# A change to a kernel

A Trainium2 kernel in Tile for eight cores. Each change is traced through the code before it is run; then its result is given, and at the end why.

## The inputs

From the reference program:

~~~python
D_MODEL = 1024
BATCH = 1
SEQ = 1024
DEPTH = 1
MIX_WIDTH = D_MODEL
SGU_WIDTH = MIX_WIDTH // 2
SGU_GROUPS = 8
SGU_GROUP_DIM = SGU_WIDTH // SGU_GROUPS
CHUNK = 128
DIFF_WIDTH = MIX_WIDTH - SGU_WIDTH
DIFF_HEADS = 4
DIFF_HEAD_DIM = DIFF_WIDTH // (2 * DIFF_HEADS)
DIFF_V_DIM = 2 * DIFF_HEAD_DIM
Q_BLOCK = 128
REL_BUCKETS = 32
REL_MAX_DIST = 128
PEER_HEADS = 8
PEER_N_KEYS = 128
PEER_EXPERTS = PEER_N_KEYS * PEER_N_KEYS
PEER_TOPK = 16
PEER_KEY_DIM = 256
PEER_HALF = PEER_KEY_DIM // 2
PEER_TOKEN_BLOCK = 128
IN_COLS = 2 * SGU_WIDTH + 3 * DIFF_WIDTH
N_ADA = 6
EPS = 1e-6
kernel_name = "hybrid_sgu_diffattn_peer_block"
_drawn_inputs = setup_float32
def setup_float32(seed: int = 0) -> dict:
    key = jax.random.key(0)
    ks = jax.random.split(key, 20)
    f32 = jnp.float32
    D = D_MODEL
    nrm = lambda k, shape, s: jax.random.normal(k, shape, f32) * s
    return {
        "x": nrm(ks[0], (BATCH, SEQ, D), 1.0),
        "c": nrm(ks[1], (BATCH, D), 1.0),
        "w_ada": nrm(ks[2], (DEPTH, D, N_ADA * D), 0.5 * D ** -0.5),
        "b_ada": nrm(ks[3], (DEPTH, N_ADA * D), 0.01),
        "norm_g": 1.0 + nrm(ks[4], (DEPTH, 4, D), 0.05),
        "w_in": nrm(ks[5], (DEPTH, D, IN_COLS), D ** -0.5),
        "sgu_ln_g": 1.0 + nrm(ks[6], (DEPTH, SGU_WIDTH), 0.05),
        "sgu_ln_b": nrm(ks[7], (DEPTH, SGU_WIDTH), 0.01),
        "sgu_w": nrm(ks[8], (DEPTH, SGU_GROUPS, CHUNK, CHUNK), CHUNK ** -0.5),
        "sgu_b": 1.0 + nrm(ks[9], (DEPTH, SGU_GROUPS, CHUNK), 0.1),
        "diff_lambda": nrm(ks[10], (DEPTH, 4, DIFF_HEAD_DIM), 0.1),
        "diff_subln_g": 1.0 + nrm(ks[11], (DEPTH, DIFF_V_DIM), 0.05),
        "rel_bias": nrm(ks[12], (REL_BUCKETS, DIFF_HEADS), 0.5),
        "w_out": nrm(ks[13], (DEPTH, MIX_WIDTH, D), MIX_WIDTH ** -0.5),
        "peer_w_query": nrm(ks[14], (DEPTH, D, PEER_HEADS * PEER_KEY_DIM), D ** -0.5),
        "peer_sub_keys": nrm(ks[15], (DEPTH, PEER_HEADS, 2, PEER_N_KEYS, PEER_HALF), PEER_HALF ** -0.5),
        "peer_u": nrm(ks[16], (DEPTH, PEER_EXPERTS, D), D ** -0.5),
        "peer_v": nrm(ks[17], (DEPTH, PEER_EXPERTS, D), D ** -0.5),
    }
def setup_float32(seed=0):
    import zlib
    import numpy as np
    out = dict(_drawn_inputs(seed))
    spreads = {}
    factors = {'sgu_ln_b': 5.417}
    for name, (base, spread) in spreads.items():
        noise = np.random.default_rng([zlib.crc32(name.encode()), seed]).standard_normal(out[name].shape)
        drawn = base * np.exp(spread * noise) if base else spread * noise
        out[name] = __import__('jax').numpy.asarray(drawn.astype(out[name].dtype))
    for name, factor in factors.items():
        out[name] = (out[name] * factor).astype(out[name].dtype)
    return out
def setup_inputs():
    return {k: jnp.asarray(v).astype(jnp.bfloat16) for k, v in setup_float32(0).items()}
~~~

## The kernel

This version passes the check below.

~~~python
import math
import numpy as np
import concourse.bass as bass
from concourse import mybir
F32 = mybir.dt.float32
F16 = mybir.dt.float16
BF16 = mybir.dt.bfloat16
U16 = mybir.dt.uint16
ALU = mybir.AluOpType
ACT = mybir.ActivationFunctionType
AX = mybir.AxisListType
ALL = ("core_a", "core_b", "hbm")
GROUPS = [list(range(8))]
EPS = 1e-6
MASKED = -60000.0
def input_shard_spec():
    return {
        "x": (None, ALL, None),
        "peer_u": (None, ALL, None),
        "peer_v": (None, ALL, None),
    }
def _bucket_onehot():
    n = np.maximum(np.arange(-1023, 1024), 0)
    nf = np.maximum(n, 1).astype(np.float32)
    large = 16 + (np.log(nf / np.float32(16)) / np.float32(math.log(8.0)) * np.float32(16)).astype(np.int32)
    b = np.where(n < 16, n, np.minimum(large, 31))
    e = np.zeros((33, 2048), np.float16)
    for i in range(2047):
        d = 1023 - i
        if d >= 0:
            e[b[d + 1023], i] = 1.0
        else:
            e[32, i] = 1.0
    return e
def kernel(tc, ins, outs):
    with tc.manual_schedule():
        _body(tc, ins, outs)
def _body(tc, ins, outs):
    nc = tc.nc
    V, S, P, PE, SY = nc.vector, nc.scalar, nc.gpsimd, nc.tensor, nc.sync
    pid = SY.partition_id()
    x_d = ins["x"][0]
    wada_d = ins["w_ada"][0]
    win_d = ins["w_in"][0]
    wout_d = ins["w_out"][0]
    wq_d = ins["peer_w_query"][0]
    sk_d = ins["peer_sub_keys"][0]
    u_d = ins["peer_u"][0]
    v_d = ins["peer_v"][0]
    out_d = outs[0][0]
    eye = np.eye(128, dtype=np.float16)
    c_eye = nc.inline_tensor(eye, name="c_eye")
    c_anti = nc.inline_tensor(np.ascontiguousarray(eye[::-1]), name="c_anti")
    c_bkt = nc.inline_tensor(_bucket_onehot(), name="c_bkt")
    c_tri = nc.inline_tensor(np.triu(np.ones((128, 128), np.float16)), name="c_tri")
    c_ind = nc.inline_tensor(np.kron(np.eye(8), np.ones((1, 64))).astype(np.float16), name="c_ind")
    lr_d = nc.dram_tensor("lr_scratch", [4, 1152], F16)
    gr_d = nc.dram_tensor("gr_scratch", [16, 128], F16)
    pool = tc.alloc_tile_pool(name="main", bufs=1)
    placed = []
    reserved = {}
    def T(shape, dt, name, a=0, b=99):
        size = 2 if dt in (F16, BF16, U16) else 4
        for n in shape[1:]:
            size *= n
        off = place(name, (size + 63) // 64 * 64, a, b)
        return pool.tile(shape, dt, name=name, tag=name, offset=off)
    def place(name, size, a, b):
        if name in reserved:
            return reserved[name]
        off = 0
        for o, e in sorted((o, o + z) for o, z, f, l in placed if f <= b and a <= l):
            if off + size <= o:
                break
            off = max(off, e)
        assert off + size <= 207 * 1024, (name, off, size)
        placed.append((off, size, a, b))
        return off
    K = 1024
    for n, z, f, l in (
        ("UT", 32 * K, 1, 9), ("wq", 32 * K, 3, 6), ("vsb", 32 * K, 7, 11), ("act", 32 * K, 6, 11), ("win", 24 * K, 0, 2), ("wing", 16 * K, 1, 3),
        ("grecv0", 8 * K, 8, 11), ("grecv1", 8 * K, 8, 11), ("grecv2", 8 * K, 8, 11), ("grecv3", 8 * K, 8, 11),
        ("h2all0", 8 * K, 5, 9), ("h2all1", 8 * K, 5, 9), ("gsend0", 8 * K, 8, 8), ("gsend1", 8 * K, 8, 8),
        ("oa0", 4 * K, 8, 8), ("oa1", 4 * K, 8, 8), ("ob0", 4 * K, 8, 8), ("ob1", 4 * K, 8, 8),
        ("grow", 4 * K, 0, 99), ("x1", 4 * K, 0, 99), ("junk", 2 * K, 0, 99), ("iot", 4 * K, 5, 8),
        ("wout", 16 * K, 0, 4), ("kall", 8 * K, 1, 3), ("vall", 8 * K, 1, 3),
    ):
        reserved[n] = place(n, z, f, l)
    ps = tc.alloc_tile_pool(name="ps", bufs=4, space=bass.MemoryType.PSUM)
    ps2 = tc.alloc_tile_pool(name="ps2", bufs=2, space=bass.MemoryType.PSUM)
    def bank(dt=F32, shape=(128, 512)):
        return ps.tile(list(shape), dt, name="bank", tag="bank")
    def bank2():
        return ps2.tile([128, 1024], F32, name="bank2", tag="bank2")
    warm = T([128, 8], F32, "warm", 0, 0)
    P.memset(warm[:], 0.0)
    smA = T([64, 128], BF16, "smA", 0, 0)
    P.memset(smA[:], 0.0)
    smB = T([64, 128], BF16, "smB", 0, 0)
    P.memset(smB[:], 0.0)
    rbx = T([33, 4], BF16, "rbx", 0, 2)
    P.memset(rbx[:], MASKED)
    mhalf = T([128, 8], F32, "mhalf")
    P.memset(mhalf[:], -0.5)
    ident = T([128, 128], F16, "ident")
    S.dma_start(out=ident[:], in_=c_eye[:])
    bada_v = ins["b_ada"][0].rearrange("(a b) -> a b", b=128)
    wada_v = wada_d.rearrange("(k p) n -> p k n", p=128)
    win_v = win_d.rearrange("(k p) n -> p k n", p=128)
    S.dma_start(out=smA[0:8, :], in_=ins["c"][0].rearrange("(a b) -> a b", b=128))
    wadaA = T([128, 8, 256], BF16, "wadaA", 0, 0)
    SY.dma_start(out=wadaA[:], in_=wada_v[:, :, bass.ds(pid * 256, 256)])
    SY.dma_start(out=smA[8:10, :], in_=bada_v[bass.ds(pid * 2, 2), :])
    xb = T([128, 1024], BF16, "xb", 0, 4)
    S.dma_start(out=xb[:], in_=x_d)
    S.dma_start(out=rbx[0:32, :], in_=ins["rel_bias"][:, :])
    ewin = T([33, 1152], F16, "ewin", 0, 2)
    SY.dma_start(out=ewin[:], in_=c_bkt[:, bass.ds((7 - pid) * 128, 1152)])
    P.dma_start(out=smB[8:40, :], in_=ins["norm_g"][0].rearrange("n (a b) -> (n a) b", b=128))
    P.dma_start(out=smB[46:47, :], in_=ins["diff_subln_g"][0:1, :])
    SY.dma_start(out=smB[42:46, :], in_=bada_v[bass.ds(pid * 4 + 16, 4), :])
    win = T([128, 8, 1536], BF16, "win", 0, 2)
    SY.dma_start(out=win[:, :, 512:1024], in_=win_v[:, :, 1536:2048])
    lamb = T([128, 256], BF16, "lamb", 0, 2)
    P.dma_start(out=lamb[:], in_=ins["diff_lambda"].rearrange("o a b -> o (a b)").broadcast_to([128, 256]))
    anti = T([128, 128], F16, "anti", 0, 3)
    P.dma_start(out=anti[:], in_=c_anti[:])
    sgub = T([8, 128], BF16, "sgub", 0, 3)
    P.dma_start(out=sgub[:], in_=ins["sgu_b"][0])
    ind8 = T([8, 512], F16, "ind8", 0, 3)
    P.dma_start(out=ind8[:], in_=c_ind[:])
    S.activation(warm[:], warm[:], ACT.Tanh)
    identb = T([128, 128], BF16, "identb")
    V.tensor_copy(identb[:], ident[:])
    junk = T([128, 1024], BF16, "junk")
    st = T([128, 16], F32, "st")
    def rstd_of(out, ms, w=1):
        P.tensor_scalar(out, ms, EPS, None, ALU.add)
        P.tensor_tensor(out, out, mhalf[:, 0:w], ALU.pow)
    tp = bank(BF16, (128, 1024))
    PE.transpose(tp[:, 0:64], smA[:], identb[0:64, 0:64])
    smt = T([128, 64], F32, "smt")
    cT = T([128, 16], F32, "cT", 0, 0)
    V.tensor_copy(cT[:], tp[:, 0:16])
    th = T([128, 8], F32, "th", 0, 0)
    S.activation(th[:], tp[:, 0:8], ACT.Tanh, scale=0.5)
    V.tensor_scalar(cT[:, 0:8], cT[:, 0:8], 0.5, None, ALU.mult)
    scT = T([128, 8], F16, "scT", 0, 4)
    V.scalar_tensor_tensor(scT[:], th[:], 1.0, cT[:, 0:8], ALU.add, ALU.mult)
    S.activation(junk[:], xb[:], ACT.Square, scale=1.0 / 32, accum_out=st[:, 0:1])
    def modulation(wa, n, name, bias, mark=None):
        mps = bank()
        for j in range(n):
            for k in range(8):
                PE.matmul(mps[:, j:j + 1], wa[:, k, j * 128:(j + 1) * 128], scT[:, k:k + 1], start=(k == 0), stop=(k == 7))
        mine = T([128, n], F32, name + "_mine", 0, 4)
        V.tensor_tensor(mine[:], mps[:, 0:n], bias, ALU.add)
        if mark is not None:
            V.tensor_copy(mark, mine[0:1, 0:2])
        every = T([128, 8, n], F32, name)
        with tc.collective(replica_groups=GROUPS, shared_outs=[every[:]], sems=1) as cc:
            inc = cc.remote_dma_broadcast_einops(every[:], mine[:], remote_sem=cc.sems[0], repeat="R p f -> S p R f")
            cc.wait_inc(cc.sems[0], inc, acquire=[every[:]])
        return every[:].rearrange("p r f -> p (r f)")
    def warmup(n):
        wb = bank()
        for _ in range(n):
            PE.matmul(wb[:], identb[:], xb[:, 0:512], start=True, stop=True)
    modA = modulation(wadaA, 2, "modA", cT[:, 8:10], win[0:1, 0, 1024:1026])
    SY.dma_start(out=win[:, :, 1024:1536], in_=win_v[:, :, 2048:2560])
    rbh = T([33, 4], F16, "rbh", 2, 2)
    V.tensor_copy(rbh[:], rbx[:])
    lrs = T([4, 1152], F16, "lrs", 2, 2)
    lb = [bank(), bank(), bank()]
    for j in range(3):
        PE.matmul(lb[j][0:4, 0:384], rbh[:], ewin[:, j * 384:j * 384 + 384], start=True, stop=True)
    V.tensor_copy(lrs[:, 0:384], lb[0][0:4, 0:384])
    S.copy(lrs[:, 384:768], lb[1][0:4, 0:384])
    V.tensor_copy(lrs[:, 768:1152], lb[2][0:4, 0:384])
    S.dma_start(out=lr_d[:, :], in_=lrs[:])
    S.dma_start(out=win[:, :, 0:512], in_=win_v[:, :, 1024:1536])
    tpb = bank(BF16, (128, 1024))
    PE.transpose(tpb[:, 0:64], smB[:], identb[0:64, 0:64])
    V.tensor_copy(smt[:], tpb[:, 0:64])
    ngT = smt[:, 8:40]
    rstd_of(st[:, 1:2], st[:, 0:1])
    dgx = T([128, 128], F16, "dgx", 0, 5)
    V.tensor_scalar(dgx[:], ident[:], st[:, 1:2], None, ALU.mult)
    tpx = [bank(), bank()]
    for k in range(8):
        PE.matmul(tpx[k // 4][:, k % 4 * 128:k % 4 * 128 + 128], xb[:, k * 128:(k + 1) * 128], dgx[:], start=True, stop=True)
    hk = T([128, 4, 1024], F16, "hk", 2, 3)
    SY.dma_start(out=hk[:], in_=bass.AP(lr_d, 0, [[1, 128], [1152, 4], [1, 1024]]))
    warmup(4)
    def scale_T(src, dst, a, b):
        for i in range(4):
            sl = slice(i * 128, i * 128 + 128)
            V.tensor_scalar(dst[0][:, i, :], src[0][:, sl], a[:, i:i + 1], b[:, i:i + 1], ALU.mult, ALU.add)
            S.activation(dst[1][:, i, :], src[1][:, sl], ACT.Identity, bias=b[:, 4 + i:5 + i], scale=a[:, 4 + i:5 + i])
    a1c = T([128, 8], F32, "a1c", 0, 1)
    V.scalar_tensor_tensor(a1c[:], modA[:, 8:16], 1.0, ngT[:, 0:8], ALU.add, ALU.mult)
    hT = [T([128, 4, 128], F16, f"hT{i}", 1, 3) for i in range(2)]
    scale_T(tpx, hT, a1c, modA[:, 0:8])
    qT = T([128, 2, 4, 128], F16, "qT", 1, 3)
    P.memset(qT[:], 0.0)
    kT = T([128, 512], F16, "kT", 1, 3)
    kb = bank()
    for h in range(4):
        for k in range(8):
            PE.matmul(kb[:, h * 128:(h + 1) * 128], win[:, k, 512 + h * 128:640 + h * 128], hT[k // 4][:, k % 4, :], start=(k == 0), stop=(k == 7))
    S.copy(kT[:], kb[:])
    vv = T([128, 512], F16, "vv", 1, 3)
    vb = bank()
    for k in range(8):
        PE.matmul(vb[:], hT[k // 4][:, k % 4, :], win[:, k, 1024:1536], start=(k == 0), stop=(k == 7))
    V.tensor_copy(vv[:], vb[:])
    lsum = T([128, 4], F32, "lsum", 2, 2)
    ljunk = T([128, 128], F32, "ljunk", 2, 2)
    for i in range(2):
        V.tensor_tensor(ljunk[:, 0:64], lamb[:, i * 128:i * 128 + 64], lamb[:, i * 128 + 64:i * 128 + 128], ALU.mult)
        V.tensor_reduce(lsum[:, i:i + 1], ljunk[:, 0:64], AX.X, ALU.add)
    S.activation(lsum[:, 2:4], lsum[:, 0:2], ACT.Exp)
    nlam = T([128, 1], F32, "nlam")
    V.scalar_tensor_tensor(nlam[:], lsum[:, 3:4], -0.2, lsum[:, 2:3], ALU.add, ALU.subtract)
    subg = T([128, 1], F32, "subg", 0, 4)
    V.tensor_scalar(subg[:], smt[:, 46:47], 0.8, None, ALU.mult)
    kall = T([128, 8, 512], F16, "kall", 1, 3)
    vall = T([128, 8, 512], F16, "vall", 1, 3)
    with tc.collective(replica_groups=GROUPS, shared_outs=[kall[:], vall[:]], sems=2) as cc:
        inc = cc.remote_dma_broadcast_einops(kall[:], kT[:], remote_sem=cc.sems[0], repeat="R p f -> S p R f")
        inc2 = cc.remote_dma_broadcast_einops(vall[:], vv[:], remote_sem=cc.sems[1], repeat="R p f -> S p R f")
        cc.wait_inc(cc.sems[0], inc, acquire=[kall[:]])
        cc.wait_inc(cc.sems[1], inc2, acquire=[vall[:]])
    qb = bank()
    for h in range(4):
        for k in range(8):
            PE.matmul(qb[:, h * 128:(h + 1) * 128], win[:, k, h * 128:128 + h * 128], hT[k // 4][:, k % 4, :], start=(k == 0), stop=(k == 7))
    for c in range(2):
        hp = slice(c * 64, c * 64 + 64)
        V.tensor_scalar(qT[hp, c], qb[hp, :].rearrange("p (h t) -> p h t", h=4), 0.125, None, ALU.mult)
    warmup(12)
    sguw = T([128, 8, 128], BF16, "sguw", 1, 3)
    tri = T([128, 128], F16, "tri", 1, 3)
    lnb = T([128, 2, 512], BF16, "lnb", 1, 3)
    wadaB = T([128, 8, 512], BF16, "wadaB", 1, 4)
    wout = T([128, 8, 1024], BF16, "wout", 0, 4)
    sk = T([128, 16, 128], BF16, "sk", 1, 6)
    uns = [T([128, 1024], BF16, f"un{i}", 3 if i < 4 else 5, 7) for i in range(8)]
    wq = T([128, 8, 2048], BF16, "wq", 3, 6)
    wq_v = wq_d.rearrange("(k p) n -> p k n", p=128)
    UT = T([128, 8, 2048], BF16, "UT", 1, 9)
    def load_u(et):
        SY.dma_start(out=uns[et % 8][:], in_=u_d[et * 128:(et + 1) * 128, :])
    def load_wq(n):
        SY.dma_start(out=wq[:, :, n * 512:(n + 1) * 512], in_=wq_v[:, :, n * 512:(n + 1) * 512])
    wing = T([128, 8, 1024], BF16, "wing", 1, 3)
    P.tensor_copy(wadaB[0:1, 0, 0:8], kall[0:1, 0, 0:8])
    SY.dma_start(out=wadaB[:], in_=wada_v[:, :, bass.ds(pid * 512 + 2048, 512)])
    SY.dma_start(out=wing[:], in_=win_v[:, :, 0:1024])
    SY.dma_start(out=sguw[:], in_=ins["sgu_w"][0].rearrange("g t s -> t g s"))
    SY.dma_start(out=tri[:], in_=c_tri[:])
    SY.dma_start(out=lnb[:, 0, :], in_=ins["sgu_ln_g"][0:1, :].broadcast_to([128, 512]))
    SY.dma_start(out=lnb[:, 1, :], in_=ins["sgu_ln_b"][0:1, :].broadcast_to([128, 512]))
    def later_loads():
        SY.dma_start(out=wout[:], in_=wout_d.rearrange("(k p) n -> p k n", p=128))
        SY.dma_start(out=sk[:], in_=sk_d.rearrange("h c n k -> (h c n) k").rearrange("(p j) k -> p j k", p=128))
        load_wq(0)
        for et in range(4):
            load_u(et)
        for n in range(1, 4):
            load_wq(n)
    def transpose_u(et, eng):
        tpu = bank(BF16, (128, 1024))
        un = uns[et % 8]
        for k in range(8):
            PE.transpose(tpu[:, k * 128:(k + 1) * 128], un[:, k * 128:(k + 1) * 128], identb[:])
        (V.tensor_copy if eng == "v" else S.copy)(UT[:, :, et * 128:(et + 1) * 128], tpu[:].rearrange("p (k e) -> p k e", k=8))
        if et < 8:
            load_u(et + 8)
    vg = T([128, 512], F32, "vg", 2, 3)
    ug = T([128, 512], F16, "ug", 2, 3)
    bs = T([128, 8], F32, "bs", 2, 3)
    vn = T([128, 512], F32, "vn", 2, 3)
    vln = T([128, 512], F16, "vln", 2, 3)
    wsT = T([128, 8, 128], F16, "wsT", 2, 3)
    ab = T([128, 1024], F16, "ab", 2, 4)
    abT = T([128, 8, 128], F16, "abT", 3, 4)
    zb = {}
    def sgu_in(i):
        if i == 0:
            zb[0] = bank2()
        c0 = (512, 0)[i]
        for k in range(8):
            PE.matmul(zb[0][:, i * 512:i * 512 + 512], hT[k // 4][:, k % 4, :], wing[:, k, c0:c0 + 512], start=(k == 0), stop=(k == 7))
        S.activation((vg, ug)[i][:], zb[0][:, i * 512:i * 512 + 512], ACT.Gelu_apprx_tanh)
    def sgu_norm():
        V.bn_stats(bs[:, 0:6], vg[:])
        V.bn_aggr(st[:, 2:4], bs[:, 0:6])
        rstd_of(st[:, 4:5], st[:, 3:4])
        V.scalar_tensor_tensor(vn[:], vg[:], st[:, 2:3], lnb[:, 0, :], ALU.subtract, ALU.mult)
    def sgu_norm2():
        V.scalar_tensor_tensor(vln[:], vn[:], st[:, 4:5], lnb[:, 1, :], ALU.mult, ALU.add)
    def sgu_w():
        tps = bank(BF16, (128, 1024))
        for g in range(8):
            PE.transpose(tps[:, g * 128:(g + 1) * 128], sguw[:, g, :], identb[:])
        V.tensor_tensor(wsT[:], tps[:].rearrange("p (g t) -> p g t", g=8), tri[:].unsqueeze(1).broadcast_to([128, 8, 128]), ALU.mult)
    def sgu_mix():
        mx = bank()
        PE.matmul(mx[:], sgub[:], ind8[:], start=True, stop=False)
        for g in range(8):
            PE.matmul(mx[:, g * 64:(g + 1) * 64], wsT[:, g, :], vln[:, g * 64:(g + 1) * 64], start=False, stop=(g == 7))
        V.tensor_tensor(ab[:, 0:512], mx[:], ug[:], ALU.mult)
    def sgu_T():
        tpg = bank(F16, (128, 1024))
        for k in range(4):
            PE.transpose(tpg[:, k * 128:(k + 1) * 128], ab[:, k * 128:(k + 1) * 128], ident[:])
        S.copy(abT[:, 0:4, :], tpg[:, 0:512].rearrange("p (k t) -> p k t", k=4))
    pp = [T([128, 1024], F16, f"pp{i}", 3, 3) for i in range(6)]
    dd = [T([128, 128], F16, f"dd{i}", 3, 3) for i in range(6)]
    aa = [T([128, 512], F16, f"aa{i}", 3, 3) for i in range(4)]
    nms = [T([128, 4], F32, f"nm{i}", 3, 3) for i in range(8)]
    so = T([128, 8], F32, "so", 3, 3)
    lbs = {}
    def logits(u):
        h, c = u // 2, u % 2
        lb2 = lbs[u] = bank2()
        for hf in range(2):
            sl = slice(hf * 512, hf * 512 + 512)
            PE.matmul(lb2[:, sl], anti[:], hk[:, h, sl], start=True, stop=False)
            PE.matmul(
                lb2[:, sl], qT[:, c, h, :], kall[:, hf * 4:hf * 4 + 4, h * 128:(h + 1) * 128],
                start=False, stop=True,
            )
        V.tensor_reduce(nms[u][:, 0:1], lb2[:], AX.X, ALU.max, negate=True)
        S.activation(pp[u % 6][:], lb2[:], ACT.Exp, bias=nms[u][:, 0:1], accum_out=nms[u][:, 1:2])
    def diag(u):
        nm, d = nms[u], dd[u % 6]
        V.reciprocal(nm[:, 2:3], nm[:, 1:2])
        if u % 2 == 0:
            V.tensor_scalar(d[:], ident[:], nm[:, 2:3], None, ALU.mult)
        else:
            V.tensor_scalar(d[:], ident[:], nm[:, 2:3], nlam[:, 0:1], ALU.mult, ALU.mult)
    obs_ = {}
    def combine(h, hf):
        at = bank()
        for b in range(4):
            j = hf * 4 + b
            for c in range(2):
                u = 2 * h + c
                PE.matmul(at[:, b * 128:(b + 1) * 128], pp[u % 6][:, j * 128:(j + 1) * 128], dd[u % 6][:], start=(c == 0), stop=(c == 1))
        ats = aa[(2 * h + hf) % 4]
        S.copy(ats[:], at[:])
    def pv(h):
        if h == 0:
            obs_[0] = bank()
        ob = obs_[0]
        for j in range(8):
            src = aa[(2 * h + j // 4) % 4]
            PE.matmul(
                ob[:, h * 128:(h + 1) * 128], src[:, (j % 4) * 128:(j % 4 + 1) * 128],
                vall[:, j, h * 128:(h + 1) * 128], start=(j == 0), stop=(j == 7),
            )
        S.activation(junk[:, h * 128:(h + 1) * 128], ob[:, h * 128:(h + 1) * 128], ACT.Square, scale=128.0 ** -0.5, accum_out=so[:, h:h + 1])
        rstd_of(so[:, 4 + h:5 + h], so[:, h:h + 1])
    def norm_head(h):
        V.tensor_scalar(ab[:, 512 + h * 128:640 + h * 128], obs_[0][:, h * 128:(h + 1) * 128], so[:, 4 + h:5 + h], None, ALU.mult)
    tpa = {}
    def head_T(h):
        if h == 0:
            tpa[0] = bank(F16, (128, 1024))
        k = 4 + h
        PE.transpose(tpa[0][:, k * 128:(k + 1) * 128], ab[:, k * 128:(k + 1) * 128], ident[:])
        S.activation(abT[:, k, :], tpa[0][:, k * 128:(k + 1) * 128], ACT.Copy, scale=subg[:, 0:1])
    skT = T([128, 16, 128], BF16, "skT", 1, 6)
    def keys_T(q):
        tpk = bank(BF16, (128, 1024))
        for k in range(8):
            PE.transpose(tpk[:, k * 128:(k + 1) * 128], sk[:, q * 8 + k, :], identb[:])
        V.tensor_copy(
            skT[:].rearrange("k c (m j) -> k j (c m)", j=16)[:, q * 8:q * 8 + 8],
            tpk[:].rearrange("p (j n) -> p j n", j=8))
    ones16 = T([128, 128], F16, "ones16", 3, 6)
    P.memset(ones16[:], 1.0)
    grow = T([128, 2, 1024], F16, "grow")
    gd = [T([128, 8, 128], F16, "gd0", 3, 4), T([128, 8, 128], F16, "gd1", 5, 6)]
    def gate_rows(i):
        for hf in range(2):
            gp = bank()
            PE.matmul(gp[:], ones16[:], gd[i][:, hf * 4:hf * 4 + 4, :], start=True, stop=True)
            S.copy(grow[:, i, hf * 512:hf * 512 + 512], gp[:])
    def combine_pair(h):
        combine(h, 0)
        combine(h, 1)
    def ymm(yb, ks, first, last):
        for k in ks:
            for n in range(2):
                PE.matmul(yb[n][:, 0:512], abT[:, k, :], wout[:, k, n * 512:(n + 1) * 512], start=(k == first), stop=(k == last))
    logits(0)
    logits(1)
    logits(2)
    modB = modulation(wadaB, 4, "modB", smt[:, 42:46], wout[0:1, 0, 0:2])
    later_loads()
    diag(0)
    logits(3)
    diag(1)
    logits(4)
    combine_pair(0)
    diag(2)
    logits(5)
    diag(3)
    pv(0)
    sgu_w()
    logits(6)
    combine_pair(1)
    diag(4)
    norm_head(0)
    logits(7)
    diag(5)
    pv(1)
    combine_pair(2)
    diag(6)
    diag(7)
    norm_head(1)
    sgu_in(0)
    sgu_norm()
    combine_pair(3)
    pv(2)
    sgu_in(1)
    head_T(0)
    head_T(1)
    pv(3)
    transpose_u(0, "v")
    a2c = T([128, 8], F32, "a2c", 3, 6)
    V.scalar_tensor_tensor(a2c[:], modB[:, 16:24], 1.0, ngT[:, 16:24], ALU.add, ALU.mult)
    gcol = T([128, 16], F16, "gcol", 3, 6)
    V.tensor_tensor(gcol[:, 0:8], modB[:, 0:8], ngT[:, 8:16], ALU.mult)
    V.tensor_tensor(gcol[:, 8:16], modB[:, 24:32], ngT[:, 24:32], ALU.mult)
    P.tensor_tensor(gd[0][:], ident[:].unsqueeze(1).broadcast_to([128, 8, 128]), gcol[:, 0:8].unsqueeze(2).broadcast_to([128, 8, 128]), ALU.mult)
    sgu_norm2()
    norm_head(2)
    sgu_mix()
    head_T(2)
    norm_head(3)
    sgu_T()
    gate_rows(0)
    head_T(3)
    yb = [bank2(), bank2()]
    ymm(yb, (4, 5, 6, 0, 1, 2, 3, 7), 4, 7)
    keys_T(0)
    yg = T([128, 1024], F32, "yg", 4, 4)
    x1 = T([128, 1024], F32, "x1")
    x1h = T([128, 1024], F16, "x1h", 4, 5)
    halves = [slice(0, 512), slice(512, 1024)]
    for n in range(2):
        S.activation(junk[:, halves[n]], yb[n][:, 0:512], ACT.Square, scale=1.0 / 32, accum_out=st[:, 5 + n:6 + n])
    for n in (1, 0):
        V.tensor_tensor(yg[:, halves[n]], yb[n][:, 0:512], grow[:, 0, halves[n]], ALU.mult)
    P.tensor_tensor(st[:, 6:7], st[:, 5:6], st[:, 6:7], ALU.add)
    rstd_of(st[:, 6:7], st[:, 6:7])
    transpose_u(1, "s")
    for n in range(2):
        sl = slice(n * 512, n * 512 + 512)
        V.scalar_tensor_tensor(x1[:, sl], yg[:, sl], st[:, 6:7], xb[:, sl], ALU.mult, ALU.add)
        S.activation(junk[:, sl], x1[:, sl], ACT.Square, scale=1.0 / 32, accum_out=st[:, 7 + n:8 + n])
    P.tensor_tensor(st[:, 7:8], st[:, 7:8], st[:, 8:9], ALU.add)
    rstd_of(st[:, 9:10], st[:, 7:8])
    V.tensor_copy(x1h[:], x1[:])
    keys_T(1)
    warmup(12)
    V.tensor_scalar(dgx[:], ident[:], st[:, 9:10], None, ALU.mult)
    tp2 = [bank(), bank()]
    for k in range(8):
        PE.matmul(tp2[k // 4][:, k % 4 * 128:k % 4 * 128 + 128], x1h[:, k * 128:(k + 1) * 128], dgx[:], start=True, stop=True)
    h2T = [T([128, 4, 128], F16, f"h2T{i}", 5, 6) for i in range(2)]
    scale_T(tp2, h2T, a2c, modB[:, 8:16])
    h2all = [T([128, 8, 512], F16, f"h2all{i}", 5, 9) for i in range(2)]
    with tc.collective(replica_groups=GROUPS, shared_outs=[t[:] for t in h2all], sems=2) as cc:
        incs = [
            cc.remote_dma_broadcast_einops(h2all[i][:], h2T[i][:].rearrange("p k t -> p (k t)"), remote_sem=cc.sems[i], repeat="R p f -> S p R f")
            for i in range(2)
        ]
        for i in range(2):
            cc.wait_inc(cc.sems[i], incs[i], acquire=[h2all[i][:]])
    TC = 16
    iot = T([128, 128, TC], F16, "iot", 5, 8)
    P.iota(iot[:], [[1, 128], [0, TC]], base=0, channel_multiplier=0, allow_small_or_imprecise_dtypes=True)
    iot16 = T([128, 16, 128], F16, "iot16", 5, 7)
    P.iota(iot16[:], [[1, 16], [0, 128]], base=0, channel_multiplier=0, allow_small_or_imprecise_dtypes=True)
    P.tensor_copy(uns[4][0:1, 0:8], h2T[0][0:1, 0, 0:8])
    for et in range(4, 8):
        load_u(et)
    qqT = T([128, 16, 128], F16, "qqT", 6, 6)
    sc = T([128, 16, 128], F32, "sc", 6, 7)
    qps = {}
    def query(q):
        qp = qps[q] = bank2()
        for i in range(4):
            hc = q * 4 + i
            for k in range(8):
                PE.matmul(qp[:, i * 128:(i + 1) * 128], wq[:, k, hc * 128:(hc + 1) * 128], h2T[k // 4][:, k % 4, :], start=(k == 0), stop=(k == 7))
        S.copy(qqT[:, q * 4:q * 4 + 4, :], qp[:, 0:512].rearrange("p (i t) -> p i t", i=4))
    def score(q):
        qp = qps[q]
        for i in range(4):
            hc = q * 4 + i
            PE.matmul(qp[:, 512 + i * 128:640 + i * 128], qqT[:, hc, :], skT[:, hc, :], start=True, stop=True)
        S.copy(sc[:, q * 4:q * 4 + 4, :], qp[:, 512:1024].rearrange("p (i t) -> p i t", i=4))
    P.tensor_tensor(gd[1][:], ident[:].unsqueeze(1).broadcast_to([128, 8, 128]), gcol[:, 8:16].unsqueeze(2).broadcast_to([128, 8, 128]), ALU.mult)
    query(0)
    transpose_u(2, "s")
    for q in range(4):
        if q < 3:
            query(q + 1)
        score(q)
    gate_rows(1)
    for et in range(3, 4):
        transpose_u(et, "s")
    act = T([128, 16, 4, 8, 32], BF16, "act", 6, 11)
    def unit(n):
        hh, et = n // 16, n % 16
        ub_ = bank()
        for k in range(8):
            PE.matmul(
                ub_[:], UT[:, k, et * 128:(et + 1) * 128],
                h2all[k // 4][:, :, k % 4 * 128 + hh * 64:k % 4 * 128 + hh * 64 + 64],
                start=(k == 0), stop=(k == 7),
            )
        S.activation(
            act[:, et, hh * 2:hh * 2 + 2].rearrange("p c r t -> p r c t"),
            ub_[:].rearrange("p (r c t) -> p r c t", r=8, c=2), ACT.Gelu_apprx_tanh,
        )
    def experts(lo, hi):
        for n in range(lo, hi):
            if 4 <= n + 1 < 16:
                transpose_u(n + 1, "s")
            unit(n)
    vsb = T([128, 16, 1024], BF16, "vsb", 7, 11)
    experts(0, 8)
    SY.dma_start(out=vsb[:], in_=v_d.rearrange("(t p) d -> p t d", p=128))
    experts(8, 11)
    NEG = -3.0e38
    s16 = T([128, 16, 16], F32, "s16", 6, 7)
    i16 = T([128, 16, 16], U16, "i16", 6, 7)
    srs = [T([128, 128], F32, f"sr{i}", 6, 7) for i in range(4)]
    def top16(vals, idxs, srcs, work):
        n = range(len(srcs))
        for i in n:
            V.max(vals[i][:, 0:8], srcs[i])
        for i in n:
            V.max_index(idxs[i][:, 0:8], vals[i][:, 0:8], srcs[i])
        for i in n:
            V.match_replace(work[i], vals[i][:, 0:8], srcs[i], NEG)
        for i in n:
            V.max(vals[i][:, 8:16], work[i])
        for i in n:
            V.max_index(idxs[i][:, 8:16], vals[i][:, 8:16], work[i])
    for hc in range(0, 16, 2):
        two = (hc, hc + 1)
        top16([s16[:, i] for i in two], [i16[:, i] for i in two], [sc[:, i, :] for i in two], [srs[i % 4][:] for i in two])
    i16f = T([128, 16, 16], F16, "i16f", 7, 7)
    V.tensor_copy(i16f[:], i16[:])
    s16v = s16[:].rearrange("p (h c) k -> p h c k", c=2)
    cand = T([128, 8, 112], F32, "cand", 7, 7)
    cA = cand[:, :, 0:64].rearrange("p h (a b) -> p h a b", a=4)
    cB = cand[:, :, 64:112].rearrange("p h (a b) -> p h a b", b=4)
    V.tensor_tensor(cA, s16v[:, :, 0, 0:4].unsqueeze(3).broadcast_to([128, 8, 4, 16]), s16v[:, :, 1, :].unsqueeze(2).broadcast_to([128, 8, 4, 16]), ALU.add)
    V.tensor_tensor(cB, s16v[:, :, 0, 4:16].unsqueeze(3).broadcast_to([128, 8, 12, 4]), s16v[:, :, 1, 0:4].unsqueeze(2).broadcast_to([128, 8, 12, 4]), ALU.add)
    t16 = T([128, 8, 16], F32, "t16", 7, 7)
    pos = T([128, 8, 16], U16, "pos", 7, 7)
    crs = [T([128, 112], F32, f"cr{i}", 7, 7) for i in range(4)]
    for h in range(0, 8, 2):
        two = (h, h + 1)
        top16([t16[:, i] for i in two], [pos[:, i] for i in two], [cand[:, i, :] for i in two], [crs[i % 4][:] for i in two])
    ge = T([128, 8, 16], F32, "ge", 7, 7)
    V.tensor_tensor(ge[:], t16[:], t16[:, :, 0:1].broadcast_to([128, 8, 16]), ALU.subtract)
    S.activation(ge[:], ge[:], ACT.Exp)
    experts(11, 14)
    pu = pos[:].rearrange("p h k -> p (h k)")
    dec = {n: T([128, 128], U16, n, 7, 7) for n in ("a1", "a2", "s4", "s2")}
    dcf = {n: T([128, 128], F16, n, 7, 7) for n in ("lt", "m1", "m2", "n1", "n2", "ra", "rb")}
    a1, a2, s4, s2 = (dec[n][:] for n in ("a1", "a2", "s4", "s2"))
    lt, m1, m2, n1, n2, ra, rb = (dcf[n][:] for n in ("lt", "m1", "m2", "n1", "n2", "ra", "rb"))
    V.tensor_scalar(a1, pu, 15, None, ALU.bitwise_and)
    V.tensor_scalar(a2, pu, 3, None, ALU.bitwise_and)
    V.tensor_scalar(s4, pu, 4, None, ALU.logical_shift_right)
    V.tensor_scalar(s2, pu, 2, None, ALU.logical_shift_right)
    V.tensor_scalar(lt, pu, 64.0, None, ALU.is_lt)
    V.tensor_tensor(m1, s4, s2, ALU.subtract)
    V.tensor_tensor(n1, a1, a2, ALU.subtract)
    V.scalar_tensor_tensor(m2, m1, 12.0, lt, ALU.add, ALU.mult)
    V.tensor_tensor(n2, n1, lt, ALU.mult)
    V.scalar_tensor_tensor(ra, s2, -12.0, m2, ALU.add, ALU.add)
    V.tensor_tensor(rb, n2, a2, ALU.add)
    i16v = i16f[:].rearrange("p (h c) k -> p h c k", c=2)
    isel = T([128, 2, 128], F16, "isel", 7, 7)
    eqs = [T([128, 16, 128], F16, f"eq{ci}", 7, 7) for ci in range(2)]
    for ci, src in ((0, ra), (1, rb)):
        V.tensor_tensor(eqs[ci][:], src.unsqueeze(1).broadcast_to([128, 16, 128]), iot16[:], ALU.is_equal)
    for ci, eng in ((0, P), (1, V)):
        e4 = eqs[ci][:].rearrange("p j (h k) -> p j h k", h=8)
        keys = i16v[:, :, ci, :].rearrange("p h j -> p j h").unsqueeze(3).broadcast_to([128, 16, 8, 16])
        eng.tensor_tensor(e4, e4, keys, ALU.mult)
    gs = T([128, 8], F32, "gs", 7, 7)
    V.tensor_reduce(gs[:], ge[:], AX.X, ALU.add)
    V.reciprocal(gs[:], gs[:])
    gate = T([128, 128], F16, "gate", 7, 7)
    V.tensor_tensor(gate[:].rearrange("p (h k) -> p h k", h=8), ge[:], gs[:].unsqueeze(2).broadcast_to([128, 8, 16]), ALU.mult)
    for ci in (1, 0):
        e = eqs[ci]
        for w in (8, 4, 2):
            V.tensor_tensor(e[:, 0:w], e[:, 0:w], e[:, w:2 * w], ALU.add)
        V.tensor_tensor(isel[:, ci, :], e[:, 0], e[:, 1], ALU.add)
    tpi = bank(F16, (128, 1024))
    PE.transpose(tpi[:, 0:128], isel[:, 0, :], ident[:])
    PE.transpose(tpi[:, 128:256], isel[:, 1, :], ident[:])
    PE.transpose(tpi[:, 256:384], gate[:], ident[:])
    pT = T([128, 3, 128], F16, "pT", 7, 8)
    V.tensor_copy(pT[:], tpi[:, 0:384].rearrange("p (a t) -> p a t", a=3))
    grecv = [T([128, 8, 16, 32], F16, f"grecv{i}", 8, 11) for i in range(4)]
    gsend = [T([128, 8, 16, 32], F16, f"gsend{i}", 8, 8) for i in range(2)]
    oas = [T([128, 128, TC], F16, f"oa{i}", 8, 8) for i in range(2)]
    obs = [T([128, 128, TC], F16, f"ob{i}", 8, 8) for i in range(2)]
    def gates(j):
        pc, tcn = j // 2, j % 2
        gsn = gsend[pc % 2]
        t0 = j * TC
        oa, obb = oas[tcn], obs[tcn]
        V.tensor_tensor(oa[:], pT[:, 0, t0:t0 + TC].unsqueeze(1).broadcast_to([128, 128, TC]), iot[:], ALU.is_equal)
        V.tensor_tensor(obb[:], pT[:, 1, t0:t0 + TC].unsqueeze(1).broadcast_to([128, 128, TC]), iot[:], ALU.is_equal)
        V.tensor_tensor(obb[:], pT[:, 2, t0:t0 + TC].unsqueeze(1).broadcast_to([128, 128, TC]), obb[:], ALU.mult)
        for q in range(2):
            gbk = bank2()
            for i in range(8):
                PE.matmul(gbk[:, i * 128:(i + 1) * 128], obb[:, :, q * 8 + i], oa[:, :, q * 8 + i], start=True, stop=True)
            tl = tcn * TC + q * 8
            S.copy(
                gsn[:, :, :, tl:tl + 8].rearrange("p r i t -> p (r i) t"),
                gbk[:].rearrange("p (t i) -> p i t", t=8),
            )
        if tcn == 1:
            with tc.collective(replica_groups=GROUPS, shared_outs=[grecv[pc][:]], sems=1) as cc:
                inc = cc.remote_dma_broadcast_einops(
                    grecv[pc][:].rearrange("p r i t -> p r (i t)"), gsn[:].rearrange("p r i t -> p r (i t)"),
                    remote_sem=cc.sems[0], rearrange="R p S f -> S p R f")
                cc.wait_inc(cc.sems[0], inc, acquire=[grecv[pc][:]])
    after = {15 + 3 * j // 2: j for j in range(8)}
    for n in range(14, 32):
        experts(n, n + 1)
        if n in after:
            gates(after[n])
    for pc in range(4):
        for e in range(0, 16, 8):
            V.tensor_tensor(act[:, e:e + 8, pc], act[:, e:e + 8, pc], grecv[pc][:].rearrange("p r i t -> p i r t")[:, e:e + 8], ALU.mult)
    yT = T([128, 8, 128], BF16, "yT", 10, 12)
    P.memset(yT[:], 0.0)
    cuts = [(0, 0, 8), (1, 0, 8), (2, 0, 8), (3, 0, 6), (3, 6, 8)]
    ysend = [T([128, 8, 32 * (c[2] - c[1])], BF16, f"ysend{i}", 10, 12) for i, c in enumerate(cuts)]
    yrecv = [T([128, 8, 32 * (c[2] - c[1])], BF16, f"yrecv{i}", 10, 12) for i, c in enumerate(cuts)]
    yg2 = T([128, 1024], F32, "yg2", 10, 12)
    xo = [T([128, 512], BF16, f"xo{n}", 10, 12) for n in range(2)]
    xall = [T([128, 8, 512], BF16, f"xall{n}", 10, 12) for n in range(2)]
    s3 = T([128, 8], F32, "s3", 10, 12)
    yrow = {}
    def vgroup(pc, dch):
        vb_ = bank()
        for et in range(16):
            PE.matmul(vb_[:, 0:256], vsb[:, et, dch * 128:(dch + 1) * 128], act[:, et, pc], start=(et == 0), stop=(et == 15))
        e = pc + (pc == 3 and dch >= 6)
        dl = dch - cuts[e][1]
        S.copy(ysend[e][:, :, dl * 32:dl * 32 + 32], vb_[:, 0:256].rearrange("p (r t) -> p r t", r=8))
    def exchange(e):
        pc, lo, hi = cuts[e]
        with tc.collective(replica_groups=GROUPS, shared_outs=[yrecv[e][:]], sems=1) as cc:
            inc = cc.remote_dma_broadcast_einops(yrecv[e][:], ysend[e][:], remote_sem=cc.sems[0], rearrange="R p S f -> S p R f")
            cc.wait_inc(cc.sems[0], inc, acquire=[yrecv[e][:]])
        with nc.allow_low_precision("sum of eight partial outputs, kept in fp32 inside"):
            V.tensor_reduce(
                yT[:, lo:hi, pc * 32:pc * 32 + 32],
                yrecv[e][:].rearrange("p r (d t) -> p d t r", d=hi - lo), AX.X, ALU.add)
    out_v = out_d.rearrange("(r c p) d -> c p r d", r=8, c=4)
    def rows(e):
        pc, lo, hi = cuts[e]
        if lo == 0:
            yrow[pc] = bank2()
        yr = yrow[pc]
        pr = slice(pc * 32, pc * 32 + 32)
        sl = slice(lo * 128, hi * 128)
        for d in range(lo, hi):
            PE.matmul(yr[:, d * 128:(d + 1) * 128], yT[:, d, :], identb[:], start=True, stop=True)
        ss = s3[pr, 0:1] if lo == 0 else s3[pr, 1:2]
        S.activation(junk[pr, sl], yr[pr, sl], ACT.Square, scale=1.0 / 32, accum_out=ss)
        V.tensor_tensor(yg2[pr, sl], yr[pr, sl], grow[pr, 1, sl], ALU.mult)
        if hi < 8:
            return
        if lo > 0:
            P.tensor_tensor(s3[pr, 0:1], s3[pr, 0:1], s3[pr, 1:2], ALU.add)
        P.tensor_scalar(s3[pr, 2:3], s3[pr, 0:1], EPS, None, ALU.add)
        P.tensor_tensor(s3[pr, 3:4], s3[pr, 2:3], mhalf[pr, 0:1], ALU.pow)
        halves = [slice(0, 512), slice(512, 1024)]
        for n, h in enumerate(halves):
            V.scalar_tensor_tensor(xo[n][pr, :], yg2[pr, h], s3[pr, 3:4], x1[pr, h], ALU.mult, ALU.add)
        with tc.collective(replica_groups=GROUPS, shared_outs=[t[pr] for t in xall], sems=2) as cc:
            incs = [cc.remote_dma_broadcast_einops(xall[n][pr], xo[n][pr, :], remote_sem=cc.sems[n], repeat="R p f -> S p R f") for n in range(2)]
            for n in range(2):
                cc.wait_inc(cc.sems[n], incs[n], acquire=[xall[n][pr]])
        for n, h in enumerate(halves):
            SY.dma_start(out=out_v[pc][:, :, h], in_=xall[n][pr])
    done = {7: 0, 15: 1, 23: 2, 29: 3, 31: 4}
    for g in range(32):
        vgroup(g // 8, g % 8)
        if g in (10, 18, 26):
            rows(g // 8 - 1)
        if g in done:
            exchange(done[g])
    rows(3)
    rows(4)
    for pl in (ps2, ps, pool):
        pl.release()
~~~

## The check

Each version is built for the chip and then run in the instruction-level simulator with its race detector on. The run must end, and the outputs must be finite and agree with the reference within bounds. A version can fail by a data race, a semaphore race, a deadlock, NaN or inf, wrong values, a read of memory that it has not written, or a refusal by the build. The simulator fills memory that was never written with NaN and refuses most reads of bytes that still belong to an earlier tile. Tile gives a tile its slot at its first write; tiles of one tag take their slots in the order in which the code first writes them, while other ready work may be reordered; a deadlock over slots is found when the kernel is built.

## Change 1, to the kernel above

~~~diff
--- before.py
+++ after.py
@@ -6,6 +6,7 @@
 F16 = mybir.dt.float16
 BF16 = mybir.dt.bfloat16
 U16 = mybir.dt.uint16
+I32 = mybir.dt.int32
 ALU = mybir.AluOpType
 ACT = mybir.ActivationFunctionType
 AX = mybir.AxisListType
@@ -54,6 +55,8 @@
     c_bkt = nc.inline_tensor(_bucket_onehot(), name="c_bkt")
     c_tri = nc.inline_tensor(np.triu(np.ones((128, 128), np.float16)), name="c_tri")
     c_ind = nc.inline_tensor(np.kron(np.eye(8), np.ones((1, 64))).astype(np.float16), name="c_ind")
+    msk = (np.arange(128)[:, None] // 32 == np.arange(16)[None, :] % 8 // 2).astype(np.float32)
+    c_msk = nc.inline_tensor(msk, name="c_msk")
     lr_d = nc.dram_tensor("lr_scratch", [4, 1152], F16)
     gr_d = nc.dram_tensor("gr_scratch", [16, 128], F16)
     pool = tc.alloc_tile_pool(name="main", bufs=1)
@@ -245,38 +248,38 @@
     wadaB = T([128, 8, 512], BF16, "wadaB", 1, 4)
     wout = T([128, 8, 1024], BF16, "wout", 0, 4)
     sk = T([128, 16, 128], BF16, "sk", 1, 6)
-    uns = [T([128, 1024], BF16, f"un{i}", 3 if i < 4 else 5, 7) for i in range(8)]
+    uns = [T([128, 8, 256], BF16, f"un{i}", 3 if i < 2 else 5, 7) for i in range(4)]
     wq = T([128, 8, 2048], BF16, "wq", 3, 6)
-    wq_v = wq_d.rearrange("(k p) n -> p k n", p=128)
-    UT = T([128, 8, 2048], BF16, "UT", 1, 9)
-    def load_u(et):
-        SY.dma_start(out=uns[et % 8][:], in_=u_d[et * 128:(et + 1) * 128, :])
-    def load_wq(n):
-        SY.dma_start(out=wq[:, :, n * 512:(n + 1) * 512], in_=wq_v[:, :, n * 512:(n + 1) * 512])
+    UT = T([128, 16, 4, 128, 2], BF16, "UT", 1, 9)
+    def load_u(g):
+        for a in range(4):
+            SY.dma_start(
+                out=uns[g % 4][a * 32:a * 32 + 32],
+                in_=u_d[g * 256:(g + 1) * 256, a * 256:(a + 1) * 256].rearrange("(m l) d -> l m d", l=32))
+    def load_wq(a):
+        SY.dma_start(
+            out=wq[a * 32:a * 32 + 32].rearrange("l (b r) n -> l b (r n)", b=4),
+            in_=wq_d[a * 256:(a + 1) * 256].rearrange("(b l r) n -> l b (r n)", b=4, l=32))
+    def transpose_u(et):
+        src = uns[et // 2 % 4][:, et % 2 * 4:et % 2 * 4 + 4, :].bitcast(I32).rearrange("p m (b l) -> p m b l", b=4)
+        dst = UT[:, et].rearrange("p b e r -> p (b e r)").bitcast(I32).rearrange("p (b m l) -> p m b l", b=4, m=4)
+        V.transpose(dst, src)
     wing = T([128, 8, 1024], BF16, "wing", 1, 3)
     P.tensor_copy(wadaB[0:1, 0, 0:8], kall[0:1, 0, 0:8])
     SY.dma_start(out=wadaB[:], in_=wada_v[:, :, bass.ds(pid * 512 + 2048, 512)])
-    SY.dma_start(out=wing[:], in_=win_v[:, :, 0:1024])
     SY.dma_start(out=sguw[:], in_=ins["sgu_w"][0].rearrange("g t s -> t g s"))
     SY.dma_start(out=tri[:], in_=c_tri[:])
-    SY.dma_start(out=lnb[:, 0, :], in_=ins["sgu_ln_g"][0:1, :].broadcast_to([128, 512]))
-    SY.dma_start(out=lnb[:, 1, :], in_=ins["sgu_ln_b"][0:1, :].broadcast_to([128, 512]))
     def later_loads():
+        SY.dma_start(out=wing[:, :, 512:1024], in_=win_v[:, :, 512:1024])
+        SY.dma_start(out=wing[:, :, 0:512], in_=win_v[:, :, 0:512])
+        SY.dma_start(out=lnb[:, 0, :], in_=ins["sgu_ln_g"][0:1, :].broadcast_to([128, 512]))
+        SY.dma_start(out=lnb[:, 1, :], in_=ins["sgu_ln_b"][0:1, :].broadcast_to([128, 512]))
         SY.dma_start(out=wout[:], in_=wout_d.rearrange("(k p) n -> p k n", p=128))
         SY.dma_start(out=sk[:], in_=sk_d.rearrange("h c n k -> (h c n) k").rearrange("(p j) k -> p j k", p=128))
-        load_wq(0)
-        for et in range(4):
-            load_u(et)
-        for n in range(1, 4):
+        for n in range(4):
             load_wq(n)
-    def transpose_u(et, eng):
-        tpu = bank(BF16, (128, 1024))
-        un = uns[et % 8]
-        for k in range(8):
-            PE.transpose(tpu[:, k * 128:(k + 1) * 128], un[:, k * 128:(k + 1) * 128], identb[:])
-        (V.tensor_copy if eng == "v" else S.copy)(UT[:, :, et * 128:(et + 1) * 128], tpu[:].rearrange("p (k e) -> p k e", k=8))
-        if et < 8:
-            load_u(et + 8)
+        for g in range(2):
+            load_u(g)
     vg = T([128, 512], F32, "vg", 2, 3)
     ug = T([128, 512], F16, "ug", 2, 3)
     bs = T([128, 8], F32, "bs", 2, 3)
@@ -380,6 +383,13 @@
         V.tensor_copy(
             skT[:].rearrange("k c (m j) -> k j (c m)", j=16)[:, q * 8:q * 8 + 8],
             tpk[:].rearrange("p (j n) -> p j n", j=8))
+    selr = T([128, 4, 128], F32, "selr", 2, 4)
+    for q in range(4):
+        P.tensor_copy(
+            selr[:, q].rearrange("p (a l) -> p a l", a=4),
+            ident[:, q // 2 * 64:q // 2 * 64 + 64].rearrange("p (l r) -> p r l", r=2)[:, q % 2].unsqueeze(1).broadcast_to([128, 4, 32]))
+    kmask = T([128, 16], F32, "kmask", 2, 4)
+    SY.dma_start(out=kmask[:], in_=c_msk[:])
     ones16 = T([128, 128], F16, "ones16", 3, 6)
     P.memset(ones16[:], 1.0)
     grow = T([128, 2, 1024], F16, "grow")
@@ -399,10 +409,10 @@
     logits(0)
     logits(1)
     logits(2)
-    modB = modulation(wadaB, 4, "modB", smt[:, 42:46], wout[0:1, 0, 0:2])
-    later_loads()
     diag(0)
     logits(3)
+    modB = modulation(wadaB, 4, "modB", smt[:, 42:46], wing[0:1, 0, 512:514])
+    later_loads()
     diag(1)
     logits(4)
     combine_pair(0)
@@ -422,35 +432,46 @@
     diag(6)
     diag(7)
     norm_head(1)
+    asc = T([128, 2, 8], F32, "asc", 3, 6)
+    V.scalar_tensor_tensor(asc[:, 0, :], modB[:, 16:24], 1.0, ngT[:, 16:24], ALU.add, ALU.mult)
+    V.tensor_copy(asc[:, 1, :], modB[:, 8:16])
+    gcol = T([128, 16], F16, "gcol", 3, 6)
+    V.tensor_tensor(gcol[:, 0:8], modB[:, 0:8], ngT[:, 8:16], ALU.mult)
+    V.tensor_tensor(gcol[:, 8:16], modB[:, 24:32], ngT[:, 24:32], ALU.mult)
     sgu_in(0)
     sgu_norm()
     combine_pair(3)
     pv(2)
+    P.tensor_tensor(gd[0][:], ident[:].unsqueeze(1).broadcast_to([128, 8, 128]), gcol[:, 0:8].unsqueeze(2).broadcast_to([128, 8, 128]), ALU.mult)
     sgu_in(1)
+    sgu_norm2()
+    norm_head(2)
     head_T(0)
     head_T(1)
     pv(3)
-    transpose_u(0, "v")
-    a2c = T([128, 8], F32, "a2c", 3, 6)
-    V.scalar_tensor_tensor(a2c[:], modB[:, 16:24], 1.0, ngT[:, 16:24], ALU.add, ALU.mult)
-    gcol = T([128, 16], F16, "gcol", 3, 6)
-    V.tensor_tensor(gcol[:, 0:8], modB[:, 0:8], ngT[:, 8:16], ALU.mult)
-    V.tensor_tensor(gcol[:, 8:16], modB[:, 24:32], ngT[:, 24:32], ALU.mult)
-    P.tensor_tensor(gd[0][:], ident[:].unsqueeze(1).broadcast_to([128, 8, 128]), gcol[:, 0:8].unsqueeze(2).broadcast_to([128, 8, 128]), ALU.mult)
-    sgu_norm2()
-    norm_head(2)
     sgu_mix()
     head_T(2)
     norm_head(3)
     sgu_T()
+    pb = bank()
+    for q in range(4):
+        PE.matmul(
+            pb[:, q * 16:q * 16 + 16], selr[:, q], asc[:].rearrange("p v k -> p (v k)"), start=True, stop=True)
+    pmx = T([128, 4, 16], F32, "pmx", 3, 6)
+    V.tensor_tensor(pmx[:], pb[:, 0:64].rearrange("p (q v) -> p q v", q=4), kmask[:].unsqueeze(1).broadcast_to([128, 4, 16]), ALU.mult)
+    a2p = T([128, 2, 8], F32, "a2p", 3, 6)
+    for v in range(2):
+        V.tensor_reduce(
+            a2p[:, v].rearrange("p (h u) -> p u h", h=2), pmx[:, :, v * 8:v * 8 + 8].rearrange("p u (a h) -> p u h a", h=2), AX.X, ALU.add)
     gate_rows(0)
+    yb = [bank2(), bank2()]
+    ymm(yb, (4, 5, 0, 1, 2, 3, 6), 4, 7)
     head_T(3)
-    yb = [bank2(), bank2()]
-    ymm(yb, (4, 5, 6, 0, 1, 2, 3, 7), 4, 7)
+    ymm(yb, (7,), 4, 7)
     keys_T(0)
     yg = T([128, 1024], F32, "yg", 4, 4)
     x1 = T([128, 1024], F32, "x1")
-    x1h = T([128, 1024], F16, "x1h", 4, 5)
+    x1h = [T([128, 4, 128], F16, f"x1h{i}", 4, 5) for i in range(2)]
     halves = [slice(0, 512), slice(512, 1024)]
     for n in range(2):
         S.activation(junk[:, halves[n]], yb[n][:, 0:512], ACT.Square, scale=1.0 / 32, accum_out=st[:, 5 + n:6 + n])
@@ -458,22 +479,26 @@
         V.tensor_tensor(yg[:, halves[n]], yb[n][:, 0:512], grow[:, 0, halves[n]], ALU.mult)
     P.tensor_tensor(st[:, 6:7], st[:, 5:6], st[:, 6:7], ALU.add)
     rstd_of(st[:, 6:7], st[:, 6:7])
-    transpose_u(1, "s")
     for n in range(2):
         sl = slice(n * 512, n * 512 + 512)
         V.scalar_tensor_tensor(x1[:, sl], yg[:, sl], st[:, 6:7], xb[:, sl], ALU.mult, ALU.add)
         S.activation(junk[:, sl], x1[:, sl], ACT.Square, scale=1.0 / 32, accum_out=st[:, 7 + n:8 + n])
     P.tensor_tensor(st[:, 7:8], st[:, 7:8], st[:, 8:9], ALU.add)
     rstd_of(st[:, 9:10], st[:, 7:8])
-    V.tensor_copy(x1h[:], x1[:])
+    for i, copy in ((0, V.tensor_copy), (1, S.copy)):
+        copy(
+            x1h[i][:].rearrange("p b (a l) -> p a b l", a=4),
+            x1[:].rearrange("p (a b l r) -> p r a b l", a=4, b=4, l=32)[:, i])
     keys_T(1)
     warmup(12)
     V.tensor_scalar(dgx[:], ident[:], st[:, 9:10], None, ALU.mult)
     tp2 = [bank(), bank()]
     for k in range(8):
-        PE.matmul(tp2[k // 4][:, k % 4 * 128:k % 4 * 128 + 128], x1h[:, k * 128:(k + 1) * 128], dgx[:], start=True, stop=True)
+        PE.matmul(tp2[k // 4][:, k % 4 * 128:k % 4 * 128 + 128], x1h[k % 2][:, k // 2, :], dgx[:], start=True, stop=True)
     h2T = [T([128, 4, 128], F16, f"h2T{i}", 5, 6) for i in range(2)]
-    scale_T(tp2, h2T, a2c, modB[:, 8:16])
+    scale_T(tp2, h2T, a2p[:, 0], a2p[:, 1])
+    for et in range(4):
+        transpose_u(et)
     h2all = [T([128, 8, 512], F16, f"h2all{i}", 5, 9) for i in range(2)]
     with tc.collective(replica_groups=GROUPS, shared_outs=[t[:] for t in h2all], sems=2) as cc:
         incs = [
@@ -487,9 +512,9 @@
     P.iota(iot[:], [[1, 128], [0, TC]], base=0, channel_multiplier=0, allow_small_or_imprecise_dtypes=True)
     iot16 = T([128, 16, 128], F16, "iot16", 5, 7)
     P.iota(iot16[:], [[1, 16], [0, 128]], base=0, channel_multiplier=0, allow_small_or_imprecise_dtypes=True)
-    P.tensor_copy(uns[4][0:1, 0:8], h2T[0][0:1, 0, 0:8])
-    for et in range(4, 8):
-        load_u(et)
+    P.tensor_copy(uns[2][0:1, 0, 0:8], h2T[0][0:1, 0, 0:8])
+    for g in range(2, 6):
+        load_u(g)
     qqT = T([128, 16, 128], F16, "qqT", 6, 6)
     sc = T([128, 16, 128], F32, "sc", 6, 7)
     qps = {}
@@ -508,21 +533,18 @@
         S.copy(sc[:, q * 4:q * 4 + 4, :], qp[:, 512:1024].rearrange("p (i t) -> p i t", i=4))
     P.tensor_tensor(gd[1][:], ident[:].unsqueeze(1).broadcast_to([128, 8, 128]), gcol[:, 8:16].unsqueeze(2).broadcast_to([128, 8, 128]), ALU.mult)
     query(0)
-    transpose_u(2, "s")
     for q in range(4):
         if q < 3:
             query(q + 1)
         score(q)
     gate_rows(1)
-    for et in range(3, 4):
-        transpose_u(et, "s")
     act = T([128, 16, 4, 8, 32], BF16, "act", 6, 11)
     def unit(n):
         hh, et = n // 16, n % 16
         ub_ = bank()
         for k in range(8):
             PE.matmul(
-                ub_[:], UT[:, k, et * 128:(et + 1) * 128],
+                ub_[:], UT[:, et, k // 2, :, k % 2],
                 h2all[k // 4][:, :, k % 4 * 128 + hh * 64:k % 4 * 128 + hh * 64 + 64],
                 start=(k == 0), stop=(k == 7),
             )
@@ -532,13 +554,8 @@
         )
     def experts(lo, hi):
         for n in range(lo, hi):
-            if 4 <= n + 1 < 16:
-                transpose_u(n + 1, "s")
             unit(n)
     vsb = T([128, 16, 1024], BF16, "vsb", 7, 11)
-    experts(0, 8)
-    SY.dma_start(out=vsb[:], in_=v_d.rearrange("(t p) d -> p t d", p=128))
-    experts(8, 11)
     NEG = -3.0e38
     s16 = T([128, 16, 16], F32, "s16", 6, 7)
     i16 = T([128, 16, 16], U16, "i16", 6, 7)
@@ -557,7 +574,15 @@
             V.max_index(idxs[i][:, 8:16], vals[i][:, 8:16], work[i])
     for hc in range(0, 16, 2):
         two = (hc, hc + 1)
+        if hc in (2, 4, 6):
+            for et in range(hc * 2, hc * 2 + 4):
+                transpose_u(et)
+            if hc == 2:
+                for g in range(6, 8):
+                    load_u(g)
+                SY.dma_start(out=vsb[:], in_=v_d.rearrange("(t p) d -> p t d", p=128))
         top16([s16[:, i] for i in two], [i16[:, i] for i in two], [sc[:, i, :] for i in two], [srs[i % 4][:] for i in two])
+    experts(0, 11)
     i16f = T([128, 16, 16], F16, "i16f", 7, 7)
     V.tensor_copy(i16f[:], i16[:])
     s16v = s16[:].rearrange("p (h c) k -> p h c k", c=2)
~~~

### Trace

1. The hunks in order.
- `I32` is named; `c_msk` is a [128, 16] fp32 constant.
- `uns` becomes four [128, 8, 256] tiles and `UT` becomes [128, 16, 4, 128, 2]; `load_u`, `load_wq` and `transpose_u` are rewritten, the last on VectorE without PSUM.
- The `wing` and `lnb` loads move into `later_loads`.
- `selr` and `kmask` are new.
- `modB` moves after `logits(3)` with its mark in `wing`.
- `asc`, `pb`, `pmx` and `a2p` replace `a2c`; `gcol`, `sgu_norm2` and `norm_head(2)` move up; `head_T(3)` moves between two `ymm` calls.
- `x1h` becomes two tiles.
- `transpose_u` calls and loads are placed after `scale_T` and inside the top-16 loop; `experts(0, 11)` follows that loop.

2. Which model column does each partition of `UT` hold? `load_u` puts `u[g*256+m*32+l, a*256+d]` at partition a*32+l, slot m. For et=0 the source takes m 0..3; et=1 takes 4..7. Viewed as I32, the shapes are [128, 4, 4, 32] on both sides. The Trainium skill's VectorE page says the transpose handles independent 32×32 blocks. So `UT[a*32+i, et, b, m*32+j, r]` = `u[et*128+m*32+j, a*256+b*64+2i+r]`. With k = 2b+r, column d = 256a+64b+2l+r.

3. Do the other contraction operands use the same order? `load_wq(a)` splits 256 rows as `(b l r)` and lands on slot `(b r)` = k, partition l of quadrant a: the same d. Each run is 4096 elements. `x1h[i]` reads `(a b l r)` at r=i and writes `p b (a l)`; the matmul takes `x1h[k % 2][:, k // 2, :]`, so k=5 gives b=2, r=1. `unit` reads `UT[:, et, k // 2, :, k % 2]`. All three agree.

4. Do scale and shift follow the order? The original index is k'·128+p', so k' = 2a + b//2 and p' = 64(b%2)+2l+r. With q = 2(b%2)+r, `selr[:, q]` picks identity column q//2·64+2l+q%2, repeated for four a: row p'. `kmask` keeps k'//2 = p//32 = a, in both halves because of `% 8`. The reduction over a leaves h = k'%2 = b//2, stored at 4h+q = 2b+r = k. For k=7: h=1, q=3, b=3, r=1. `a2p[:, 0]` is the scale, `a2p[:, 1]` the shift, as `asc` filled them. Only one nonzero term enters each sum.

5. Are those operands legal? `selr` and `asc` are both fp32, and fp32 matmul loads its own weights. `pb` uses 64 columns of one bank, each matmul `start=True, stop=True`. `pmx` has one PSUM input on VectorE. GpSimd reads only SBUF `ident`. `kmask` is an fp32 to fp32 DMA, no cast on SY. Closed.

6. Could the I32 transpose alter bits? The VectorE page says integer operands are converted to fp32 and are exact only below 2^24; a packed bf16 pair exceeds that. But a transpose does no arithmetic: that page lists TRANSPOSE as a mode of the reshape unit in front of the crossbar. Whether the stream converters touch it, the Trainium skill does not say. The printed lines show a pure move with equal dtypes, so this stays the riskiest point without a shown fault.

7. Is every `uns` slot loaded before its transpose and free before its reload? g=0,1 go to slots 0,1 in `later_loads`; et 0..3 follow `scale_T`. Then g=2..5 fill slots 2,3,0,1; 4 and 5 follow the transposes of et 0..3 in code order. At hc=2, et 4..7 read slots 2,3; then g=6,7 refill them. At hc=4, et 8..11 read slots 0,1 (g=4,5). At hc=6, et 12..15 read slots 2,3 (g=6,7). Tile places the waits from tile accesses. The mark in `uns[2][0:1, 0, 0:8]` lies inside the a=0 load. All 16 blocks of `UT` precede `experts(0, 11)`.

8. Is `wing` complete? The mark writes columns 512:514, the first DMA covers 512:1024, the second 0:512; `sgu_in(0)` reads the former, `sgu_in(1)` the latter. `lnb` is loaded before its readers in code order. `kmask` stands on SY before the loads behind the mark, and needs nothing from `modB`.

9. Can a bank cycle arise? Around `pb` the long-held `bank` tiles are `obs_[0]` until `norm_head(3)` and `tpa[0]` until `head_T(3)`. That leaves two slots for `mx`, `tpg`, `pb` and two `gp`, each drained by an instruction already in line on VectorE or ScalarE. VectorE reaches `pmx` after `norm_head(3)`; PE issues `pb` after `sgu_T`, whose input was written earlier. No cycle. `yb` takes both `bank2` slots after `lbs[7]` and `zb[0]` are read.

10. Does splitting `ymm` break accumulation? The first call runs 4,5,0,1,2,3,6, with `start` at 4; the second runs 7 with `stop`. `head_T(3)` between them writes `tpa[0]`, another bank, so its flag cannot clear `yb`'s bits. Each `yb[n]` has its own bank. `abT[:, 6]` was written by `head_T(2)`.

11. Space in phase 3. The reserved buffers leave 112K to 176K and 186K to 207K: 87040 bytes. Running first fit in call order from 112K: `wadaB` ends at 30912; `sk` must skip `h2all` and sits at 32768; `un0`, `un1` end at 45056; `abT` ends at 56320; `pp0` to `pp3` end at 64512. `pp4`, `pp5` take 186K to 190K. Globals take 190K to 191K, `aa` 191K to 195K, the last `nms` and `so` reach 195K+320, `skT` 199K+320, `selr` 201K+320, `kmask` and `ones16` 201K+640, `gd0` 203K+640. `modB_mine`, `modB`, `asc`, `gcol`, `pmx`, `a2p` add 640 bytes: 204K+256, below 207K. `un2`, `un3` fall at 96K and 100K, vacated by `kall`. The sum fits with 2816 bytes left.

12. Lifetimes: `selr` and `kmask` (2 to 4) end at `pb` and `pmx`, before phase 5 writes. The `vsb` load at hc=2 reuses `wq` bytes, whose last readers, the four `query` calls, are earlier in code. `uns` ends at hc=6, before phase 8 tiles.

13. Weighing: no step reached a fault. The riskiest new access is the I32 `V.transpose` into `UT`; its indices are closed by `UT[:, et, k // 2, :, k % 2]`, and only its exactness rests on unstated engine detail. If that failed, wrong values would be first. The forecast is a pass.

Verdict before the run: it passes the check (chance of passing: 83 in 100).

### Result

The version passed the check.

## Why change 1 passed

A near version read memory that it had not written, or went out of bounds:

~~~text
concourse.bass_interp.WorkerFailure: Worker process crashed during simulation: 1 (exit code 1), 2 (exit code 1), 3 (exit code 1), 4 (exit code 1), 5 (exit code 1), 6 (exit code 1), 7 (exit code 1), 8 (exit code 1)
Worker 1 raised RuntimeError: Attempt to read data for sbuf tensor UT_360 (id: 56) accessed memory that's uninitialized
(The other workers' errors are in this exception's `raised`, and on stderr.)
~~~

From that version to this one:

~~~diff
--- before.py
+++ after.py
@@ -557,9 +557,4 @@
             unit(n)
     vsb = T([128, 16, 1024], BF16, "vsb", 7, 11)
-    for g in range(6, 8):
-        load_u(g)
-    experts(0, 8)
-    SY.dma_start(out=vsb[:], in_=v_d.rearrange("(t p) d -> p t d", p=128))
-    experts(8, 11)
     NEG = -3.0e38
     s16 = T([128, 16, 16], F32, "s16", 6, 7)
@@ -583,5 +578,10 @@
             for et in range(hc * 2, hc * 2 + 4):
                 transpose_u(et)
+            if hc == 2:
+                for g in range(6, 8):
+                    load_u(g)
+                SY.dma_start(out=vsb[:], in_=v_d.rearrange("(t p) d -> p t d", p=128))
         top16([s16[:, i] for i in two], [i16[:, i] for i in two], [sc[:, i, :] for i in two], [srs[i % 4][:] for i in two])
+    experts(0, 11)
     i16f = T([128, 16, 16], F16, "i16f", 7, 7)
     V.tensor_copy(i16f[:], i16[:])
~~~

The place most easily broken is the order of `UT` writes and reads. In the passing version `transpose_u(et)` runs for et 0 to 3 after `scale_T`, and for 4 to 15 inside the top-16 loop at hc 2, 4 and 6. `experts(0, 11)` stands after that loop, so `unit(0)` to `unit(10)` read `UT[:, et, k // 2, :, k % 2]` only for blocks that earlier code has written.

The near version had `experts(0, 8)` and `experts(8, 11)` before the loop, while its transposes for et 4 and up were already inside it. In code order `unit(4)` is then the first to read a block that nothing has written. The message says that a read of `UT_360` "accessed memory that's uninitialized", which fits; it does not name the block, so et=4 is likely, not stated.

The rule comes from the code and the message: a read placed in the code before the write has no earlier writer to wait for, so the simulator meets unwritten bytes.

The near version also called `load_u` for g 6 and 7 before the loop. Those refill slots 2 and 3, which et 4 to 7 still need from g 2 and 3. Moving the calls after the hc=2 transposes keeps that data. What the early refill alone would give is not run.

On a chip. No chip run of this version is shown, and a pass in the simulator leaves that open.

The trace in hindsight. The forecast was right. Step 7 decided it: "All 16 blocks of `UT` precede `experts(0, 11)`", and it also checked the slot refills by g that the near version had wrong. The final weighing put the I32 transpose first and left this order unranked, though the near run shows it was the place that broke.

Step 11 holds on a recount: `sk` ends at 32768+4096 = 36864, `un0` and `un1` add 4096 bytes each and end at 45056, and 207K less 204K+256 is 3072-256 = 2816.

The pass settles, for the simulator only, that the I32 transpose keeps packed pairs.

To carry over. When a change moves the writes of a shared tile into a later loop, check for every block that its reader stands after its writer in the code, and that a slot's reload stands after its last reader.
